# A change to a kernel

A Trainium2 kernel in raw Bass. Each change is traced through the code before it is run; then its result is given, and at the end why.

## The inputs

From the reference program:

~~~python
D_MODEL = 1024
BATCH = 1
SEQ = 1024
DEPTH = 1
N_MIXERS = 3
NORM_EPS = 1e-6
POOL_WINDOWS = (2, 4, 8, 16)
POOL_GROUPS = len(POOL_WINDOWS)
POOL_CH = D_MODEL // POOL_GROUPS
SCONV_WIDTH = 3
SSM_EXPAND = 2
SSM_D_INNER = SSM_EXPAND * D_MODEL
SSM_HEAD_DIM = 64
SSM_HEADS = SSM_D_INNER // SSM_HEAD_DIM
SSM_GROUPS = 4
SSM_STATE = 128
SSM_CONV_WIDTH = 4
SSM_CHUNK = 128
SSM_CONV_DIM = SSM_D_INNER + 2 * SSM_GROUPS * SSM_STATE
SSM_IN_DIM = SSM_D_INNER + SSM_CONV_DIM + SSM_HEADS
MOE_GROUPS = 4
MOE_EXPERTS_PER_GROUP = 8
MOE_EXPERTS = MOE_GROUPS * MOE_EXPERTS_PER_GROUP
MOE_TOP_K = 2
MOE_D_FF = 512
MOE_BLOCK = 128
N_POOL_LAYERS = len(range(0, DEPTH, N_MIXERS))
N_SCONV_LAYERS = len(range(1, DEPTH, N_MIXERS))
N_SSM_LAYERS = len(range(2, DEPTH, N_MIXERS))
kernel_name = "hybrid_pool_conv_ssd_hmoe"
_drawn_inputs = setup_inputs
def setup_inputs(seed: int = 0) -> dict:
    key = jax.random.key(seed)
    ks = jax.random.split(key, 24)
    f32 = jnp.float32
    d = D_MODEL
    def nrm(k, shape, fan_in):
        return jax.random.normal(k, shape, f32) * (fan_in ** -0.5)
    def gain(k, shape):
        return 1.0 + 0.05 * jax.random.normal(k, shape, f32)
    dt0 = jnp.exp(jax.random.uniform(ks[13], (N_SSM_LAYERS, SSM_HEADS), f32)
                  * (np.log(0.1) - np.log(0.001)) + np.log(0.001))
    dt_bias = dt0 + jnp.log(-jnp.expm1(-dt0))
    a_log = jnp.log(jax.random.uniform(ks[14], (N_SSM_LAYERS, SSM_HEADS), f32, 1.0, 16.0))
    return {
        "x": jax.random.normal(ks[0], (BATCH, SEQ, d), f32),
        "norm_mix": gain(ks[1], (DEPTH, d)),
        "norm_ffn": gain(ks[2], (DEPTH, d)),
        "norm_final": gain(ks[3], (d,)),
        "pool_w": nrm(ks[4], (N_POOL_LAYERS, POOL_GROUPS, POOL_CH, POOL_CH), POOL_CH),
        "pool_scale": gain(ks[5], (N_POOL_LAYERS, d)),
        "sconv_in_w": nrm(ks[6], (N_SCONV_LAYERS, d, 3 * d), d),
        "sconv_taps": nrm(ks[7], (N_SCONV_LAYERS, SCONV_WIDTH, d), SCONV_WIDTH),
        "sconv_out_w": nrm(ks[8], (N_SCONV_LAYERS, d, d), d),
        "ssm_in_w": nrm(ks[9], (N_SSM_LAYERS, d, SSM_IN_DIM), d),
        "ssm_conv_w": nrm(ks[10], (N_SSM_LAYERS, SSM_CONV_WIDTH, SSM_CONV_DIM), SSM_CONV_WIDTH),
        "ssm_conv_b": 0.01 * jax.random.normal(ks[11], (N_SSM_LAYERS, SSM_CONV_DIM), f32),
        "ssm_dt_bias": dt_bias,
        "ssm_a_log": a_log,
        "ssm_d": gain(ks[12], (N_SSM_LAYERS, SSM_HEADS)),
        "ssm_norm_w": gain(ks[15], (N_SSM_LAYERS, SSM_D_INNER)),
        "ssm_out_w": nrm(ks[16], (N_SSM_LAYERS, SSM_D_INNER, d), SSM_D_INNER),
        "router_group_w": nrm(ks[17], (DEPTH, d, MOE_GROUPS), d),
        "router_group_b": 0.01 * jax.random.normal(ks[18], (DEPTH, MOE_GROUPS), f32),
        "router_expert_w": nrm(ks[19], (DEPTH, d, MOE_EXPERTS), d),
        "router_expert_b": 0.01 * jax.random.normal(ks[20], (DEPTH, MOE_EXPERTS), f32),
        "expert_w_gu": nrm(ks[21], (DEPTH, MOE_EXPERTS, d, 2 * MOE_D_FF), d),
        "expert_w_down": nrm(ks[22], (DEPTH, MOE_EXPERTS, MOE_D_FF, d), MOE_D_FF),
    }
def setup_inputs(seed=0):
    import zlib
    import numpy as np
    out = dict(_drawn_inputs(seed))
    spreads = {}
    factors = {'router_group_b': 3.305, 'router_expert_b': 4.576}
    for name, (base, spread) in spreads.items():
        noise = np.random.default_rng([zlib.crc32(name.encode()), seed]).standard_normal(out[name].shape)
        drawn = base * np.exp(spread * noise) if base else spread * noise
        out[name] = __import__('jax').numpy.asarray(drawn.astype(out[name].dtype))
    for name, factor in factors.items():
        out[name] = (out[name] * factor).astype(out[name].dtype)
    return out
~~~

## The kernel

This version passes the check below. Parts that the changes do not touch are left out, as marked.

~~~python
from contextlib import ExitStack
import numpy as np
import concourse.bass as bass
from concourse import mybir
def hybrid_pool_moe(nc, x, norm_mix, norm_ffn, norm_final, pool_w, pool_scale,
                    w_rg, b_rg, w_re, b_re, w_gu, w_down, out):
    f32, f32r, bf16, f16 = mybir.dt.float32, mybir.dt.float32r, mybir.dt.bfloat16, mybir.dt.float16
    i32, u32 = mybir.dt.int32, mybir.dt.uint32
    ALU, ACT, AX = mybir.AluOpType, mybir.ActivationFunctionType, mybir.AxisListType.X
    P = 128
    TOKENS, D = x.shape[1], x.shape[2]
    TILES = TOKENS // P
    EPS = 1e-6
# ... lines 14 to 16 left out
    E = w_re.shape[2]
    NJ = E // NG
    NL = NG + E
    K = 2
    F = w_down.shape[2]
    KD, KF = D // P, F // P
    N = 512
    OVERFLOW, MORE = K * TOKENS // P + 2, TOKENS // P - 1
    BLOCKS = E + OVERFLOW + 1
    PAIR = 2 * D
# ... lines 27 to 30 left out
    H = P // 2
    FIRST_SMALL, LAST_SMALL, EVERY = 5, 27, 2
    SMALLS = (LAST_SMALL - FIRST_SMALL) // EVERY + 1
# ... lines 34 to 39 stand in the diff
    gu_rows = w_gu[0].rearrange("e (p k) f -> e p (k f)", k=KD)
    dn_rows = w_down[0].rearrange("e (p k) d -> e p (k d)", k=KF)
    x_rows = x[0]
    out_rows = out[0]
    normed = nc.dram_tensor("normed", [TOKENS, D], f32).ap()
    total = nc.dram_tensor("total", [TOKENS, D], f32).ap()
    ctx = ExitStack()
    with ctx:
        def sem(name):
            return ctx.enter_context(nc.semaphore(name))
        KB = 1024
# ... lines 51 to 53 left out
        def at(name, shape, dt, offset):
            return nc.alloc_sbuf_tensor_at(name, shape, dt, offset=base + offset)
        def small(name, shape, dt):
            return ctx.enter_context(nc.sbuf_tensor(name, shape, dt))
        SLOT = 4 * PAIR
        raw = [at(f"raw{q}", [P, PAIR], f32, q * SLOT) for q in range(RAW)]
        w_lo = [at(f"w_lo{q}", [P, PAIR], f32r, q * SLOT) for q in range(RAW)]
        HI = RAW * SLOT
        WORK = HI + SPLIT * SLOT
        NFIN = WORK + 32 * KB
        w_hi = at("w_hi", [P, SPLIT, PAIR], f32r, HI)
        nfin = at("nfin", [P, D], f32, NFIN)
        lower = at("lower", [P, D], f32, NFIN)
# ... lines 67 to 69 left out
        MIX, RES, RW = MIX_SLOT * SLOT, RES_SLOT * SLOT, RW_SLOT * SLOT
        res = at("res", [P, TILES, D], f32, RES)
        xg = at("xg", [P, XG, D], f32, WORK)
# ... lines 73 to 78 left out
        ysb = at("ysb", [P, D], f32, WORK + 28 * KB)
        kept_y = [at(f"kept_y{k}", [P, D], f32, WORK + (12 + 4 * k) * KB) for k in range(IN_BANKS)]
# ... lines 81 to 84 left out
        for m in range(MAIN):
            for _ in range(next((n for s, n in GIVEN.items() if m == s * PER_STEP - (PER_STEP - GU_PAIRS)), 0)):
                in_hi.append(in_raw.pop())
            r, h = (in_raw.index(min(in_raw)), in_hi.index(min(in_hi))) if m >= FIRST else (m % RAW, m % SPLIT)
# ... lines 89 to 95 left out
        end_raw = sorted(range(RAW - SPARE), key=lambda r: in_raw[r])[:TILES // 2 + 1]
        end_free = [in_raw[r] + 1 for r in end_raw]
# ... lines 98 to 104 stand in the diff
        pw_hi = at("pw_hi", [P, KD, 2 * P], f32r, MIX)
        pw_lo = at("pw_lo", [P, KD, 2 * P], f32r, MIX + 8 * KB)
        pt_hi = [at(f"pt_hi{n}", [P, KD, P], f32r, where) for n, where in enumerate((MIX + 16 * KB, WORK + 28 * KB))]
        pt_lo = [at(f"pt_lo{n}", [P, KD, P], f32r, where) for n, where in enumerate((MIX + 20 * KB, NFIN))]
        nx = at("nx", [P, 2, D], f32, WORK)
# ... lines 110 to 120 left out
        junk = at("junk", [P, D], bf16, WORK + 22 * KB)
        nf_all = at("nf_all", [P, D], f32, WORK + 24 * KB)
        pw_in = at("pw_in", [P, KD, 2 * P], f32, RW)
        pw = at("pw", [P, KD, 2 * P], f32, RW + 8 * KB)
        sc_row = at("sc_row", [1, D], f32, RW + 16 * KB)
# ... lines 126 to 184 left out
        room(6 * SLOT, 12 * SLOT)
# ... lines 186 to 202 left out
        pick = small("pick", [P, K, TILES, E], bf16)
        t8 = [small(f"t8_{n}", [P, TILES], f32) for n in range(8)]
        rank16 = small("rank16", [P, KT], f32)
        counts = small("counts", [P, E], f32)
        n_over_f = small("n_over_f", [P, 1], f32)
        ident = small("ident", [P, P], f32)
        bias = small("bias", [P, NL], f32)
        ss = small("ss", [P, TILES], f32)
        rs = small("rs", [P, TILES], f32)
        ss2 = small("ss2", [P, TILES], f32)
        rs2 = small("rs2", [P, TILES], f32)
        eps = small("eps", [P, 1], f32)
        gate = small("gate", [P, KT], f32)
        gate_part = small("gate_part", [P, 3, KT], bf16)
# ... lines 217 to 222 stand in the diff
        extra = small("extra", [P, E], f32)
        steps7 = small("steps7", [P, MORE], f32)
        dst_now = small("dst_now", [P, 1], i32)
        n_over = small("n_over", [P, 1], i32)
        psum = ctx.enter_context(nc.psum_tensor("psum", [P, 8, N], f32))
        bank = lambda b, n=1: psum[:, b:b + n, :].rearrange("p b n -> p (b n)")
        PT, PY, NXT, LG, MISC, SLOTS = bank(0, 2), bank(2, 2), bank(4, 2), bank(6), bank(7), bank(0)
        GU, Y, XT, HT = bank(0, 2), bank(2, 2), bank(4, 2), bank(6)
# ... lines 231 to 313 left out
        x_split = sem("x_split")
# ... lines 315 to 317 left out
        h_hi_done = sem("h_hi_done")
        h_split = sem("h_split")
        y_copied = sem("y_copied")
# ... lines 321 to 330 stand in the diff
        out_made = sem("out_made")
        out_stored = sem("out_stored")
        block = ctx.enter_context(nc.Block(no_gpsimd_drain=True))
        def expert(s):
            swapped = {0: E - 1, E - 1: 0, 3 * NJ - 1: E - LATE, E - LATE: 3 * NJ - 1}
# ... lines 336 to 338 left out
        def small_turn(q0, turn):
            return turn + (q0 - FIRST_SMALL) // EVERY
# ... lines 341 to 353 left out
        def lead(s):
            return min(4, 2 + max(0, s - (E - LATE - 1)))
# ... lines 356 to 363 left out
        def landed(q, turn):
# ... lines 365 to 375 left out
        def up_to(following, one, s, n):
            while following[0] < min(start(s) + n, MAIN):
                one(*place(following[0]))
# ... lines 379 to 384 stand in the diff
        def _(sp):
            def load_x(i):
# ... lines 387 to 393 left out
            sp.dma_start(nf_all[:], norm_ffn.to_broadcast([P, D])).then_inc(nf_in, 16)
# ... lines 395 to 412 left out
            def step(s, s0, turn):
# ... lines 414 to 417 left out
                for j in parts(s0):
                    if isinstance(s, int) and pair(s, j) == RW_SLOT:
                        sp.wait_ge(pw_split, 2)
                    if isinstance(s, int) and RES_SLOT <= pair(s, j) < MIX_SLOT:
                        for i in (2 * (pair(s, j) - RES_SLOT), 2 * (pair(s, j) - RES_SLOT) + 1):
                            sp.wait_ge(res_made, i + 1)
                            sp.dma_start(total[i * P:(i + 1) * P, :], res[:, i, :])\
# ... lines 425 to 437 left out
                    if before >= 0:
                        sp.wait_ge(raw_in[raw_of[before]], landed(before, turn))
# ... lines 440 to 442 left out
            sp.dma_start(nfin[:], norm_final.rearrange("(a d) -> a d", a=1).to_broadcast([P, D]))\
                .then_inc(nfin_in, 16)
            sp.wait_ge(over_made, 1)
            n = sp.value_load(n_over[0:1, 0:1], min_val=0, max_val=OVERFLOW)
            def finish(turn):
                for i in range(TILES):
                    sp.wait_ge(pair_used, end_free[i // 2])
                    sp.dma_start(end_tile(i), total[i * P:(i + 1) * P, :]).then_inc(y_in[i], 16)
                for i in range(TILES):
                    sp.wait_ge(out_made, turn * TILES + i + 1)
                    sp.dma_start(out_rows[i * P:(i + 1) * P, :], end_tile(i)).then_inc(out_stored, 16)
            sp.wait_ge(y_stored, 16 * (E - LATE))
            finish(0)
            with sp.If(n):
                sp.wait_ge(out_stored, 16 * TILES)
                sp.wait_ge(late_stored, 16 * LATE)
# ... lines 459 to 468 left out
                sp.wait_ge(y_stored, n * 16 + 16 * E)
# ... lines 470 to 473 left out
            sp.wait_ge(late_stored, 16 * LATE)
        @block.gpsimd
        def _(pool):
            chain = [0]
            def link(ins):
                chain[0] += 1
# ... lines 480 to 485 stand in the diff
            nc.gpsimd.memset(halo[:], 1.0)
            nc.gpsimd.iota(count0[:], [[0, NG]], base=1, channel_multiplier=1,
# ... lines 488 to 493 left out
            for g, w in enumerate(WINDOWS):
# ... lines 495 to 498 left out
            for g, w in enumerate(WINDOWS):
# ... lines 500 to 503 left out
            for g, w in enumerate(WINDOWS):
# ... lines 505 to 512 left out
            def tokens(where):
                return nc.gpsimd.iota(where, [[0, K], [P, TILES]], base=-TOKENS, channel_multiplier=1,
# ... lines 515 to 527 left out
            fixed = [expert(p) for p in range(HEAD)] + [expert(p) for p in range(E - LATE, E)]
            for n, e in enumerate(fixed):
# ... lines 530 to 537 left out
            nc.gpsimd.memset(want[:, E - LATE - 1:E - LATE], float(RANKED - 1))
            nc.gpsimd.iota(want[:, E - LATE:E], [[1, LATE]], base=RANKED + HEAD, channel_multiplier=0,
                           allow_small_or_imprecise_dtypes=True)
            nc.gpsimd.tensor_scalar(apart[:, 0:1], e_col[:], float(E), float(STATIC), ALU.is_ge, ALU.mult)
            nc.gpsimd.tensor_scalar(apart[:, 1:2], e_col[:], float(E), float(STATIC), ALU.is_lt, ALU.mult)
            nc.gpsimd.tensor_tensor(eye2[:], ident[:, 0:E], ident[:, E:2 * E], ALU.add).then_inc(sort_consts, 1)
# ... lines 544 to 551 left out
            def last_row(s, more):
                return TOKENS - 1 if isinstance(s, int) else pool.snap((s | (more * TOKENS - 1)) & (TOKENS - 1))
            def column(s):
                return slice(s, s + 1) if isinstance(s, int) else bass.ds(s, 1)
            def gather_rows(g, rows, most, slots=P):
                pool.indirect_dma_start(
                    out=xg[0:slots, g, :], out_offset=None, in_=normed[:, :],
                    in_offset=bass.IndirectOffsetOnAxis(ap=rows[0:slots].bitcast(u32), axis=0),
                    bounds_check=most, oob_is_err=False).then_inc(gathered[g], 16)
            def gather(s, g, copies, rows):
                nc.gpsimd.tensor_copy(src_now[:, g:g + 1], rows).then_inc(idx_now, 1)
                pool.wait_ge(idx_now, copies)
                gather_rows(g, src_now[:, g:g + 1], last_row(s, 1))
            def scatter_rows(rows, most, slots=P):
                pool.indirect_dma_start(
                    out=total[:, :], out_offset=bass.IndirectOffsetOnAxis(ap=rows[0:slots].bitcast(u32), axis=0),
                    in_=ysb[0:slots, :], in_offset=None, bounds_check=most, oob_is_err=False,
                    compute_op=ALU.add).then_inc(y_stored, 16)
# ... lines 570 to 573 left out
            def first_scatter():
# ... lines 575 to 577 left out
                pool.wait_ge(y_copied, 1)
                scatter_rows(dst_now[:], TOKENS - 1)
            def scatter(s):
                pool.wait_ge(y_stored, s * 16)
                pool.wait_ge(y_copied, s + 1)
                scatter_rows(src_all[:, column(s)], TOKENS - 1, H if is_small(s) else P)
            def further_scatter(s, copies):
                pool.wait_ge(y_stored, s * 16)
                put(column(s), copies)
                pool.wait_ge(y_copied, s - 1)
                scatter_rows(dst_now[:], last_row(s, 2))
            pool.wait_ge(tables_made, 1)
            for s in range(XG):
                gather_rows(s, src_all[:, column(expert(s))], TOKENS - 1)
            def step(s, s0, turn):
# ... lines 593 to 595 left out
                if s < E - XG:
# ... lines 597 to 599 left out
                    else:
                        gather_rows(s % XG, src_all[:, column(s + XG)], TOKENS - 1, H if is_small(s + XG) else P)
                if 1 < s <= E - LATE:
                    scatter(s - 1)
            main_steps(step)
            pool.wait_ge(over_made, 1)
            n = pool.value_load(n_over[0:1, 0:1], min_val=0, max_val=OVERFLOW)
            def late_rows(k):
# ... lines 608 to 616 stand in the diff
                pool.indirect_dma_start(out=out_rows[:, :], out_offset=late_rows(k), in_=late_tile(k),
                                        in_offset=None, bounds_check=TOKENS - 1, oob_is_err=False)\
                    .then_inc(late_stored, 16)
            with pool.If(n):
                pool.wait_ge(late_stored, 16 * LATE)
                pool.wait_ge(pair_used, MAIN)
                pool.wait_ge(y_copied, E - IN_BANKS)
# ... lines 624 to 632 stand in the diff
                nc.gpsimd.iota(over_iota[:], [[1, E]], base=0, channel_multiplier=0,
                               allow_small_or_imprecise_dtypes=True)
# ... lines 635 to 638 left out
                pool.wait_ge(over_tables, 1)
                with pool.Fori(0, n) as v:
# ... lines 641 to 646 stand in the diff
            def sum_squares(where, rows, i, sums):
                chain[0] += 1
                nc.scalar.activation(where, rows, ACT.Square, accum_out=sums[:, i:i + 1])\
                    .then_inc(act_step, 1)
            def root(i, sums, roots):
                act.wait_ge(act_step, chain[0])
                return nc.scalar.activation(roots[:, i:i + 1], sums[:, i:i + 1], ACT.Sqrt,
                                            scale=1.0 / D, bias=eps[:])
            def root_mean_square(where, rows, i, sums, roots):
                sum_squares(where, rows, i, sums)
                return root(i, sums, roots)
            def square(i):
                act.wait_ge(x_in[i], 16)
                root_mean_square(junk[:], res[:, i, :], i, ss, rs).then_inc(squares, 1)
            def split_x(i):
# ... lines 662 to 664 left out
                nc.scalar.activation(xs[0][:, i % XS, :], res[:, i, :], ACT.Identity,
                                     scale=rs[:, i:i + 1]).then_inc(xs_first, 1)
            def split_rest(i):
                act.wait_ge(rest_made, i + 1)
                nc.scalar.activation(xs[1][:, i % XS, :], x_rest[:], ACT.Copy).then_inc(xs_second, 1)
            def split_pooled(i):
# ... lines 671 to 673 left out
                nc.scalar.activation(pt_hi[i % 2][:].rearrange("p k t -> p (k t)"), PT, ACT.Copy)\
                    .then_inc(pt_hi_done, 1)
            def square_2(i):
                act.wait_ge(res_made, i + 1)
                root_mean_square(junk[:], res[:, i, :], i, ss2, rs2).then_inc(squares2, 1)
            def copy_turned(i):
# ... lines 680 to 682 left out
                nc.scalar.activation(nxT[:, i % 2, :, :].rearrange("p k t -> p (k t)"), NXT, ACT.Copy)\
                    .then_inc(nxT_copied, 1)
            def router_exps():
# ... lines 686 to 689 left out
                nc.scalar.activation(warm[:, 1:2], eps[:], ACT.Silu)
            def split_pair(s, s0, j, turn=0):
                q = raw_at(s0, j)
                act.wait_ge(raw_in[q], landed(pair(s0, j), turn))
# ... lines 694 to 697 left out
                nc.scalar.activation(hi_at(s0, j), raw[q][:], ACT.Copy).then_inc(hi_done, 1)
            act.wait_ge(consts, 1)
            nc.scalar.activation(root_of_eps[:], eps[:], ACT.Sqrt)
# ... lines 701 to 703 left out
            def split_pool_w(h):
                act.wait_ge(pw_made, h + 1)
                half = slice(h * KD // 2, (h + 1) * KD // 2)
                nc.scalar.activation(pw_hi[:, half, :], pw[:, half, :], ACT.Copy).then_inc(pw_hi_done, 1)
# ... lines 708 to 734 left out
            nc.scalar.activation(warm[:, 0:1], eps[:], ACT.Exp)
            def split_x_block(s, few=False):
                act.wait_ge(x_turned, s + 1)
                if few:
                    nc.scalar.activation(x_hi[:, :, 0:H], XT.rearrange("p (k t) -> p k t", k=KD)[:, :, 0:H],
                                         ACT.Copy).then_inc(x_hi_done, 1)
                else:
                    nc.scalar.activation(x_hi[:].rearrange("p k t -> p (k t)"), XT, ACT.Copy)\
                        .then_inc(x_hi_done, 1)
            def copy_lower(s, gu_end):
                act.wait_ge(pair_used, gu_end)
                act.wait_ge(hid_made, s)
                nc.scalar.activation(lower[0:H, :], GU[H:P, :], ACT.Copy).then_inc(lower_copied, 1)
            def split_first_x():
                for h, (turned, split) in enumerate(((half_x_turned, half_x_hi_done), (x_turned, x_hi_done))):
                    half = slice(h * KD // 2, (h + 1) * KD // 2)
                    act.wait_ge(turned, 1)
                    nc.scalar.activation(x0_hi[:, half, :].rearrange("p k t -> p (k t)"),
                                         XT[:, h * N:(h + 1) * N], ACT.Copy).then_inc(split, 1)
            def silu_block(s, gu_end, gu=GU):
# ... lines 755 to 757 left out
                nc.scalar.activation(silu[:], gu[:, 0:F], ACT.Silu).then_inc(silu_done, 1)
            def silu_of_sums(s, turn):
                act.wait_ge(summed, turn + 1)
                act.wait_ge(hid_made, s)
                nc.scalar.activation(silu[0:H, :], lower[0:H, 0:F], ACT.Silu).then_inc(silu_done, 1)
            def split_h_block(s, dn_end, turned=HT, hi=h_hi):
# ... lines 764 to 766 left out
                nc.scalar.activation(hi[:].rearrange("p k t -> p (k t)"), turned, ACT.Copy)\
                    .then_inc(h_hi_done, 1)
            def copy_y(gates, dn_end, stored, y=Y):
                act.wait_ge(pair_used, dn_end)
                if stored is not None:
                    act.wait_ge(y_stored, stored * 16)
                nc.scalar.activation(ysb[:], y, ACT.Identity, scale=gates).then_inc(y_copied, 1)
# ... lines 774 to 803 left out
            def step(s, s0, turn):
                if s < FREE_STEP:
                    early_step(s)
                    return
# ... lines 808 to 817 stand in the diff
                    up_to(split_next, split_pair, s, n + 1)
                    silu_of_sums(s - 1, small_turn(s - 1, 0))
                else:
# ... lines 821 to 831 left out
                if s == E - 1:
                    up_to(split_next, split_pair, s, 2 * PER_STEP)
                    act.wait_ge(pair_used, start(s))
                    act.wait_ge(y_stored, 16 * (E - LATE))
                    col = E - LATE
                    nc.scalar.activation(ysb[:], Y, ACT.Identity, scale=gate_all[:, col:col + 1])\
# ... lines 838 to 855 stand in the diff
                    kept = kept_y[k][:]
                    col = E - IN_BANKS + k
                    nc.scalar.activation(kept, y, ACT.Identity, scale=gate_all[:, col:col + 1]).then_inc(late_kept, 1)
                with act.Fori(0, n) as v:
                    first = v * PER_STEP + MAIN
                    def over_pair(j):
                        act.wait_ge(raw_in[j], v * 16 + 16 * (loads[j] + 1))
                        act.wait_ge(pair_used, first + (j - SPLIT + 1))
                        nc.scalar.activation(w_hi[:, j % SPLIT, :], raw[j][:], ACT.Copy)\
# ... lines 865 to 877 left out
        def _(dve):
            chain = [0]
            def link(ins):
                chain[0] += 1
                ins.then_inc(dve_step, 1)
                dve.wait_ge(dve_step, chain[0])
            V = nc.vector
            def scale_x(i):
                dve.wait_ge(squares, i + 1)
                V.reciprocal(rs[:, i:i + 1], rs[:, i:i + 1]).then_inc(scales, 1)
            def make_rest(i):
# ... lines 889 to 891 left out
                V.scalar_tensor_tensor(x_rest[:], res[:, i, :], rs[:, i:i + 1], xs[0][:, i % XS, :],
                                       ALU.mult, ALU.subtract).then_inc(rest_made, 1)
# ... lines 894 to 903 left out
            for g, w in enumerate(WINDOWS):
                last = V.tensor_scalar(count0[:, g:g + 1], count0[:, g:g + 1], float(w), None, ALU.min)
            link(last)
            for g, w in enumerate(WINDOWS):
                last = V.tensor_scalar(short0[:, g:g + 1], count0[:, g:g + 1], -1.0, float(w), ALU.mult, ALU.add)
            link(last)
            scale_x(0)
            for g, w in enumerate(WINDOWS):
                V.scalar_tensor_tensor(band0[:, g, :], ident[:], short0[:, g:g + 1], band[:, g, :],
                                       ALU.mult, ALU.add)
            make_rest(0)
            dve.wait_ge(nm_turned, 1)
            for g, w in enumerate(WINDOWS):
                last = V.tensor_scalar(nm[:, 2 * g:2 * g + 2], MISC[:, 2 * g:2 * g + 2], 1.0 / w, None,
                                       ALU.mult)
            link(last)
            def make_pool_w(h):
                for c in range(h * KD // 2, (h + 1) * KD // 2):
                    g = c // 2
                    last = V.scalar_tensor_tensor(pw[:, c, :], pw_in[:, c, :], nm[:, c:c + 1],
                                                  PY[:, g * 2 * P:(g + 1) * 2 * P], ALU.mult, ALU.mult)
# ... lines 925 to 952 left out
            def norm_2(m):
# ... lines 954 to 957 left out
                V.scalar_tensor_tensor(nx[:, m % 2, :], res[:, m, :], rs2[:, m:m + 1], nf_all[:],
                                       ALU.mult, ALU.mult).then_inc(nx_made, 1)
# ... lines 960 to 964 left out
            def take_logits(i0, i1, last_bank):
                n = i1 - i0
                i = slice(i0, i1)
                sums = last_bank[:, 0:n * NL].rearrange("p (i e) -> p i e", e=NL)
# ... lines 969 to 995 left out
            for i in range(TILES + 1):
# ... lines 997 to 1006 left out
                if i == 1:
# ... lines 1008 to 1010 left out
                    V.tensor_tensor(wr[:, :, NG:NL], wr_e[:].rearrange("p (k e) -> p k e", k=KD),
                                    bc(nf_cols[:], 2, [P, KD, E]), ALU.mult).then_inc(wr_made, 1)
# ... lines 1013 to 1047 left out
            def sort_experts():
                rows = slice(0, 2 * E)
# ... lines 1050 to 1104 left out
            def overflow_tables():
# ... lines 1106 to 1142 left out
                V.tensor_tensor(over_at[:], over_bin[:], bc(over_token[:], 2, bins), ALU.mult)
                for n in range(3):
                    V.tensor_tensor(over_gate[n][:], over_bin[:], bc(gate_part[:, n, :], 2, bins), ALU.mult)
# ... lines 1146 to 1149 left out
                V.tensor_scalar(src_all[:, E:E + OVERFLOW], OVER_SLOTS[:, 1:BINS], float(TOKENS), None, ALU.add)
                V.tensor_copy(gate_all[:, E:E + OVERFLOW], OVER_GATES[:, 1:BINS]).then_inc(over_tables, 1)
            def low_x(s, few=False):
                dve.wait_ge(x_hi_done, s + 1)
                if few:
                    V.tensor_tensor(x_hi[:, :, H:P], XT.rearrange("p (k t) -> p k t", k=KD)[:, :, 0:H],
                                    x_hi[:, :, 0:H].bitcast(f32), ALU.subtract).then_inc(x_split, 1)
                    return
                V.tensor_tensor(x_lo[:].rearrange("p k t -> p (k t)"), XT,
                                x_hi[:].rearrange("p k t -> p (k t)").bitcast(f32), ALU.subtract)\
                    .then_inc(x_split, 1)
            def low_first_x():
                for h, (done, split) in enumerate(((half_x_hi_done, half_x_split), (x_hi_done, x_split))):
                    half = slice(h * KD // 2, (h + 1) * KD // 2)
                    dve.wait_ge(done, 1)
                    V.tensor_tensor(x0_lo[:, half, :].rearrange("p k t -> p (k t)"), XT[:, h * N:(h + 1) * N],
                                    x0_hi[:, half, :].rearrange("p k t -> p (k t)").bitcast(f32), ALU.subtract)\
                        .then_inc(split, 1)
            def add_lower(turn):
                dve.wait_ge(lower_copied, turn + 1)
                V.tensor_tensor(lower[0:H, :], GU[0:H, :], lower[0:H, :], ALU.add).then_inc(summed, 1)
            def hidden_of_sums(s):
                dve.wait_ge(silu_done, s + 1)
                dve.wait_ge(hid_turned, s)
                V.tensor_tensor(hid[0:H, :], silu[0:H, :], lower[0:H, F:2 * F], ALU.mult).then_inc(hid_made, 1)
            def hidden(s, gu=GU):
# ... lines 1176 to 1178 left out
                V.tensor_tensor(hid[:], silu[:], gu[:, F:2 * F], ALU.mult).then_inc(hid_made, 1)
# ... lines 1180 to 1213 left out
            def step(s, s0, turn):
                if s < FREE_STEP:
                    early_step(s)
                    return
                n = lead(s) - 1
# ... lines 1219 to 1226 stand in the diff
                    low_x(s)
                    up_to(low_next, low_pair, s, n + 1)
                    hidden_of_sums(s - 1)
                else:
                    hidden(s - 1)
                    if s < E:
# ... lines 1233 to 1252 stand in the diff
                dve.wait_ge(pair_used, dn_end)
                V.scalar_tensor_tensor(late_tile(k), y, gate_all[:, col:col + 1], late_tile(k),
                                       ALU.mult, ALU.add).then_inc(late_sum, 1)
            low_next = [FIRST]
# ... lines 1257 to 1273 stand in the diff
                    def over_pair(j):
                        dve.wait_ge(hi_done, v * PER_STEP + (MAIN + j + 1))
                        V.tensor_tensor(w_lo[j][:], raw[j][:],
# ... lines 1277 to 1285 left out
                for i in range(TILES):
                    final_norm(i, 1)
        @block.tensor
        def _(pe):
# ... lines 1290 to 1297 left out
            def every(rows, k, c):
                return rows.rearrange("t (p k) -> t k p", k=k)[:, c, :]
            def pool_tile(i):
# ... lines 1301 to 1305 left out
                for c in range(KD):
# ... lines 1307 to 1310 left out
                    for n, (x, par, mask, c0, width) in enumerate(terms):
# ... lines 1312 to 1314 left out
            def mix_tile(i):
# ... lines 1316 to 1320 left out
                for g in range(NG):
                    terms = [(a, b, c) for c in (2 * g, 2 * g + 1)
                             for a, b in ((pt_hi[i % 2], pw_hi), (pt_hi[i % 2], pw_lo), (pt_lo[i % 2], pw_hi))]
                    for n, (a, b, c) in enumerate(terms):
# ... lines 1325 to 1334 left out
            def logits_tile(i):
# ... lines 1336 to 1338 left out
                sums = PT[:, 0:NL] if i == TILES - 1 else LG[:, i * NL:(i + 1) * NL]
                for c in range(KD):
                    last = mm(sums, nxT[:, i % 2, c, :], wr[:, c, :],
# ... lines 1342 to 1405 left out
            def place_tables():
                pe.wait_ge(both_copied, 1)
                small_cols = slice(FIRST_SMALL, LAST_SMALL + 1, EVERY)
                rows = slice(0, 2 * E)
# ... lines 1410 to 1412 left out
                mm(BOTH_SMALL, first, perm[rows, :, small_cols], start=True, stop=True).then_inc(placed, 1)
# ... lines 1414 to 1420 left out
            def turn_x(s, g, landed):
                pe.wait_ge(gathered[g], landed)
                if not (isinstance(s, int) and s == 0):
                    pe.wait_ge(x_split, s)
# ... lines 1425 to 1437 left out
            def gu_pair(s, j, q, b_hi, b_lo, few=False):
                if isinstance(s, int) and s == 0:
                    if j == 0:
                        pe.wait_ge(half_x_split, 1)
                    if j == GU_PAIRS // 2:
                        pe.wait_ge(x_split, 1)
# ... lines 1444 to 1446 left out
                if j == 0:
                    pe.wait_ge(x_split, s + 1)
# ... lines 1449 to 1457 left out
            def dn_pair(s, j, q, b_hi, b_lo, y=Y, copied=None, hi=h_hi, lo=h_lo):
                if j == 0:
                    pe.wait_ge(h_split, s + 1)
                    if not (isinstance(s, int) and s in (0, E - 1)):
                        pe.wait_ge(y_copied, s if copied is None else copied)
# ... lines 1463 to 1493 left out
            with pe.If(n):
                pe.wait_ge(over_rows, 1)
                pe.wait_ge(late_kept, IN_BANKS)
# ... lines 1497 to 1525 left out
~~~

## The check

Each version is built for the chip and then run in the instruction-level simulator with its race detector on. The run must end, and the outputs must be finite and agree with the reference within bounds. A version can fail by a data race, a semaphore race, a deadlock, NaN or inf, wrong values, a read of memory that it has not written, or a refusal by the build. The simulator fills memory that was never written with NaN and refuses most reads of bytes that still belong to an earlier tile. The race detector takes semaphore waits and drains, with what follows from them, as order. Queue order serves between TensorE's matmuls and transposes, except in the row-tile case below; on another engine it does not order a compute instruction's write after an earlier compute instruction's read, whatever the distance. It also counts as data races, when nothing orders them, two engines on one PSUM bank and 32-partition quadrant, reads included; two matmuls from different row tiles of one tiling mode into one bank and quadrant; and two Pool instructions in which different Q7 cores both read or both write the same 16 partitions, the cores being counted from each operand's start partition. A wait on an engine's compute instruction covers its earlier compute instructions. Most reads of SBUF or PSUM bytes last written under another tensor's name are refused, padding included.

## Change 1, to the kernel above

~~~diff
--- before.py
+++ after.py
@@ -34,6 +34,7 @@
     HEAD = 4
     RANKED = E - HEAD - 3
     LATE, IN_BANKS = 3, 2
+    END_EARLY = 4
     FREE_STEP = HEAD
     GIVEN = {HEAD: 2, E - 10: 2}
     SPARE = sum(GIVEN.values())
@@ -98,7 +99,7 @@
         END_H = end_raw[TILES // 2]
         h2_hi = at("h2_hi", [P, KF, P], f32r, END_H * SLOT)
         h2_lo = at("h2_lo", [P, KF, P], f32r, END_H * SLOT + 2 * KB)
-        end_junk = at("end_junk", [P, D], bf16, END_H * SLOT + 4 * KB)
+        end_junk = [at(f"end_junk{n}", [P, D], bf16, END_H * SLOT + (4 + 2 * n) * KB) for n in range(2)]
         XS = 3
         xs = [at(f"xs{n}", [P, XS, D], bf16, HI + n * XS * 2 * KB) for n in range(3)]
         x_rest = at("x_rest", [P, D], f32, HI + 3 * XS * 2 * KB)
@@ -217,6 +218,7 @@
         gate_all = small("gate_all", [P, BLOCKS], f32)
         gate_now = small("gate_now", [P, 1], f32)
         warm = small("warm", [P, 2], f32)
+        minus_half = small("minus_half", [P, 1], f32)
         src_all = small("src_all", [P, BLOCKS], i32)
         src_now = small("src_now", [P, XG], i32)
         order = small("order", [P, E], i32)
@@ -321,10 +323,12 @@
         y_stored = sem("y_stored")
         y_in = [sem(f"y_in{i}") for i in range(TILES)]
         nfin_in = sem("nfin_in")
-        squares3 = sem("squares3")
+        nfin_copied = sem("nfin_copied")
+        squared = sem("squared")
+        meant = sem("meant")
+        rooted = sem("rooted")
         late_in = [sem(f"late_in{k}") for k in range(LATE)]
         late_sum = sem("late_sum")
-        late_square = sem("late_square")
         late_made = sem("late_made")
         late_stored = sem("late_stored")
         late_kept = sem("late_kept")
@@ -379,6 +383,10 @@
                 following[0] += 1
         def late_tile(k):
             return xg[:, (E - LATE + k) % XG, :]
+        def whole_turn(i, turn):
+            return turn * (TILES + LATE) + i + (1 if i < END_EARLY or turn else 2)
+        def late_turn(k):
+            return TILES + k + 1 if k else END_EARLY + 1
         def end_tile(i):
             return raw[end_raw[i // 2]][:, (i % 2) * D:(i % 2 + 1) * D]
         @block.sync
@@ -480,6 +488,7 @@
                 ins.then_inc(consts, 1)
                 pool.wait_ge(consts, chain[0])
             nc.gpsimd.memset(eps[:], EPS)
+            nc.gpsimd.memset(minus_half[:], -0.5)
             nc.gpsimd.memset(ones_row[:], 1.0)
             nc.gpsimd.memset(ident[:], 0.0)
             nc.gpsimd.memset(band[:], 1.0)
@@ -608,9 +617,31 @@
                 return bass.IndirectOffsetOnAxis(ap=src_all[:, column(E - LATE + k)].bitcast(u32), axis=0)
             pool.wait_ge(x_turned, E)
             pool.wait_ge(y_stored, 16 * (E - LATE))
-            for k in range(LATE):
+            for k in range(1, LATE):
                 pool.indirect_dma_start(out=late_tile(k), out_offset=None, in_=total[:, :], in_offset=late_rows(k),
                                         bounds_check=TOKENS - 1, oob_is_err=False).then_inc(late_in[k], 16)
+            pool.wait_ge(y_copied, E - IN_BANKS)
+            pool.indirect_dma_start(out=ysb[:], out_offset=None, in_=total[:, :], in_offset=late_rows(0),
+                                    bounds_check=TOKENS - 1, oob_is_err=False,
+                                    compute_op=ALU.add).then_inc(late_in[0], 16)
+            def root(turn, sums, roots, i):
+                pool.wait_ge(squared, turn)
+                nc.gpsimd.tensor_scalar(sums[:, i:i + 1], sums[:, i:i + 1], 1.0 / D, EPS, ALU.mult, ALU.add)\
+                    .then_inc(meant, 1)
+                pool.wait_ge(meant, turn)
+                nc.gpsimd.tensor_tensor(roots[:, i:i + 1], sums[:, i:i + 1], minus_half[:], ALU.pow)\
+                    .then_inc(rooted, 1)
+            def final_root(i, turn):
+                root(whole_turn(i, turn), ss, rs, i)
+            def late_root(k):
+                root(late_turn(k), ss2, rs2, k)
+            for i in range(END_EARLY):
+                final_root(i, 0)
+            late_root(0)
+            for i in range(END_EARLY, TILES):
+                final_root(i, 0)
+            for k in range(1, LATE):
+                late_root(k)
             pool.wait_ge(out_stored, 16 * TILES)
             for k in range(LATE):
                 pool.wait_ge(late_made, k + 1)
@@ -624,9 +655,9 @@
                 for k, kept in enumerate((ysb[:], kept_y[0][:], kept_y[1][:])):
                     if k > 0:
                         pool.wait_ge(late_kept, k)
+                    how = {"compute_op": ALU.add} if k > 0 else {}
                     pool.indirect_dma_start(out=total[:, :], out_offset=late_rows(k), in_=kept, in_offset=None,
-                                            bounds_check=TOKENS - 1, oob_is_err=False,
-                                            compute_op=ALU.add).then_inc(y_stored, 16)
+                                            bounds_check=TOKENS - 1, oob_is_err=False, **how).then_inc(y_stored, 16)
                     pool.wait_ge(y_stored, 16 * (E - LATE + k + 1))
                 nc.gpsimd.iota(over_steps[:], [[P, MORE]], base=P, channel_multiplier=0,
                                allow_small_or_imprecise_dtypes=True)
@@ -641,6 +672,8 @@
                     pool.wait_ge(x_turned, v + E)
                     gather(v + E, 0, v * 2 + 3, src_all[:, column(v + E)])
                     further_scatter(v + E, v * 2 + 4)
+                for i in range(TILES):
+                    final_root(i, 1)
         @block.scalar
         def _(act):
             chain = [0]
@@ -808,10 +841,12 @@
                 n = lead(s)
                 up_to(split_next, split_pair, s, n)
                 if s == E:
+                    act.wait_ge(nfin_in, 16)
+                    act.wait_ge(x_split, E)
+                    nc.scalar.activation(XT, nfin[:], ACT.Copy).then_inc(nfin_copied, 1)
                     act.wait_ge(pair_used, end_free[TILES // 2])
                     for i in range(3):
                         final_square(i, 0)
-                    nc.scalar.activation(warm[:, 1:2], eps[:], ACT.Silu)
                 if is_small(s - 1):
                     copy_lower(s - 1, start(s - 1) + GU_PAIRS)
                     split_x_block(s)
@@ -838,18 +873,27 @@
                         .then_inc(y_copied, 1)
             def final_square(i, turn):
                 act.wait_ge(y_in[i], 16 * (turn + 1))
-                root_mean_square(end_junk[:], end_tile(i), i, ss, rs).then_inc(squares3, 1)
+                square_of(whole_turn(i, turn), end_tile(i), i, ss)
+            def square_of(turn, rows, i, sums):
+                if turn > 2:
+                    act.wait_ge(squared, turn - 2)
+                nc.scalar.activation(end_junk[turn % 2][:], rows, ACT.Square, accum_out=sums[:, i:i + 1])\
+                    .then_inc(squared, 1)
+            def late_square_of(k, rows):
+                if k == 0:
+                    act.wait_ge(late_in[0], 16)
+                else:
+                    act.wait_ge(late_sum, k)
+                square_of(late_turn(k), rows, k, ss2)
             split_next = [FIRST]
             main_steps(step)
             act.wait_ge(over_made, 1)
             n = act.value_load(n_over[0:1, 0:1], min_val=0, max_val=OVERFLOW)
-            def late_squares(k):
-                act.wait_ge(late_sum, k + 1)
-                root_mean_square(end_junk[:], late_tile(k), k, ss2, rs2).then_inc(late_square, 1)
-            for i in range(4, TILES):
+            late_square_of(0, ysb[:])
+            for i in range(END_EARLY, TILES):
                 final_square(i, 0)
-            for k in range(LATE):
-                late_squares(k)
+            for k in range(1, LATE):
+                late_square_of(k, late_tile(k))
             with act.If(n):
                 act.wait_ge(pair_used, MAIN)
                 for k, y in enumerate((Y, GU)):
@@ -1219,8 +1263,8 @@
                 up_to(low_next, low_pair, s, n)
                 if s == E:
                     up_to(low_next, low_pair, s, PER_STEP)
-                    dve.wait_ge(nfin_in, 16)
-                    for i in range(3):
+                    dve.wait_ge(nfin_copied, 1)
+                    for i in range(2):
                         final_norm(i, 0)
                 if is_small(s - 1):
                     add_lower(small_turn(s - 1, 0))
@@ -1233,20 +1277,18 @@
                         low_x(s, is_small(s))
                 up_to(low_next, low_pair, s, n + 3)
                 if s == E:
-                    late_add_copied()
-                    final_norm(3, 0)
+                    final_norm(2, 0)
                     low_h(s - 1, hi=h2_hi, lo=h2_lo)
                 else:
                     low_h(s - 1)
             def final_norm(i, turn):
-                dve.wait_ge(squares3, turn * TILES + i + 1)
-                link(V.reciprocal(rs[:, i:i + 1], rs[:, i:i + 1]))
-                V.scalar_tensor_tensor(end_tile(i), end_tile(i), rs[:, i:i + 1], nfin[:],
+                dve.wait_ge(rooted, whole_turn(i, turn))
+                V.scalar_tensor_tensor(end_tile(i), end_tile(i), rs[:, i:i + 1], nfin[:] if turn else XT,
                                        ALU.mult, ALU.mult).then_inc(out_made, 1)
-            def late_add_copied():
-                dve.wait_ge(late_in[0], 16)
-                dve.wait_ge(y_copied, E - IN_BANKS)
-                V.tensor_tensor(late_tile(0), ysb[:], late_tile(0), ALU.add).then_inc(late_sum, 1)
+            def late_norm(k, rows):
+                dve.wait_ge(rooted, late_turn(k))
+                V.scalar_tensor_tensor(late_tile(k), rows, rs2[:, k:k + 1], XT,
+                                       ALU.mult, ALU.mult).then_inc(late_made, 1)
             def late_add(k, y, dn_end):
                 col = E - LATE + k
                 dve.wait_ge(late_in[k], 16)
@@ -1257,17 +1299,15 @@
             main_steps(step)
             dve.wait_ge(over_made, 1)
             n = dve.value_load(n_over[0:1, 0:1], min_val=0, max_val=OVERFLOW)
-            def late_norm(k):
-                dve.wait_ge(late_square, k + 1)
-                link(V.reciprocal(rs2[:, k:k + 1], rs2[:, k:k + 1]))
-                V.scalar_tensor_tensor(late_tile(k), late_tile(k), rs2[:, k:k + 1], nfin[:],
-                                       ALU.mult, ALU.mult).then_inc(late_made, 1)
-            for i in range(4, TILES):
+            final_norm(3, 0)
+            late_norm(0, ysb[:])
+            for i in range(END_EARLY, TILES - 1):
                 final_norm(i, 0)
             late_add(1, Y, MAIN - GU_PAIRS // 2)
             late_add(2, GU, MAIN)
-            for k in range(LATE):
-                late_norm(k)
+            final_norm(TILES - 1, 0)
+            for k in range(1, LATE):
+                late_norm(k, late_tile(k))
             with dve.If(n):
                 overflow_tables()
                 with dve.Fori(0, n) as v:
~~~

### Trace

1. The diff in order.
   - Constants: `END_EARLY = 4`. `end_junk` becomes two bf16 buffers at `END_H * SLOT` + 4 KB and + 6 KB. New `minus_half` is [P,1] f32.
   - Semaphores: `squares3` and `late_square` go; `nfin_copied`, `squared`, `meant` and `rooted` come. Helpers `whole_turn` and `late_turn` are added.
   - Pool: memset of `minus_half`; late gathers for k=1,2 only; an accumulating gather into `ysb`; `root` on `ss`/`rs` and `ss2`/`rs2`; in the overflow branch, the first scatter of `ysb` becomes plain, and eight more roots follow the loop.
   - ACT: copies `nfin` into PSUM `XT` (banks 4 and 5), only squares now, and drops a warming Silu.
   - DVE: final norms read `XT`, wait on `rooted`, and are reordered. `late_add_copied` goes and `late_norm` moves.

2. Turn numbers, with TILES=8 and LATE=3. `whole_turn(i,0)` gives 1..4 for i=0..3 and 6..9 for i=4..7. `late_turn` gives 5, 10, 11. `whole_turn(i,1)` gives 12..19. ACT issues squares 0,1,2 at step E. The square for i=3 must stand in left-out lines, since both old and new tails start at 4. Then come late 0 (turn 5), i=4..7 (6..9), late 1 and 2 (10, 11). Pool's roots run 0..3, late 0, 4..7, late 1, 2: the same sequence. Each of `squared`, `meant`, `rooted` has one incrementing engine in order, so each value names one increment.

3. Junk buffers. SLOT is 4*2048 = 8 KB. h2_hi takes 0–2 KB, h2_lo 2–4, end_junk0 4–6, end_junk1 6–8: an exact fit. Is the slot an end tile? `end_tile` uses `end_raw[0..3]`, while `END_H` is `end_raw[4]`. It is free after `act.wait_ge(pair_used, end_free[TILES // 2])`. Turn 3 rewrites buffer 1 after `squared` 1, turn 19 after 17. No write overlaps an unfinished one.

4. `XT` as home for the gain: can ACT's write meet an earlier user? `act.wait_ge(x_split, E)` is met by DVE's `low_x(E-1)`, the last reader, which itself followed `x_hi_done` (ACT's read) and `x_turned` (PE's write). Outside the overflow branch, banks in use afterwards are GU 0–1, Y 2–3, HT 6. `low_h(s - 1, hi=h2_hi, lo=h2_lo)` overrides no turned bank. Left-out PE lines could hold other bank uses, but none is shown. The operands are f32, 1024 columns, two banks. The Trainium skill on PSUM allows 4-byte ScalarE writes and one PSUM tensor input per VectorE instruction; `scalar_tensor_tensor` here has SBUF rows and `XT` alone in PSUM.

5. Can the overflow path overwrite `XT` while a late norm reads it? `turn_x` for v+E waits on `gathered`, issued by Pool after `late_stored`, which followed `late_made` 3. All first-turn readers are done by then. Turn 1 uses `nfin[:]` instead; DVE's order after the nfin load comes through `nfin_copied`.

6. New wait of ACT on `nfin_in`: does it form a cycle? At step E-1 ACT runs `up_to(..., 2 * PER_STEP)`, capped at MAIN, so every weight pair has already landed and SP can reach the nfin load. Its own waits (lines 440–442) are left out; formerly DVE waited for it before `hidden(E-1)`, so it could not depend on that hidden block. A dependency on ACT's last silu is not shown. DVE at step E then needs `nfin_copied` before its final norms and its hidden block, and ACT needs only DVE's step E-1 for `x_split`.

7. First roots. `final_norm(0)` needs `rooted` 1, Pool's. Pool must first pass `x_turned` E, `y_stored` 16*29 and `y_copied` 30. The thirtieth copy is ACT's at s == E-1, before ACT's step E. The twenty-nine scatters are the first plus s=1..28. None needs DVE's step E, so Pool arrives. ACT's squares 0..2 then precede its silu, and DVE's norms 0 and 1 precede hidden, without a loop.

8. `ysb`. ACT writes all 128 rows, Pool waits `y_copied` 30, then the gather adds `total` rows. The Trainium skill on DMA puts accumulation on the GpSimd queue and warns against any other access meanwhile: ACT reads `ysb` only after `late_in[0]` 16, and the scatters into `total` have all completed. DVE's `late_norm(0)` reads it after `rooted` 5, which follows `squared` 5. Does `late_tile(0)` now hold unwritten data? `late_norm(0)` writes it whole under the `xg` name. Its former reader, PE's turn, precedes DVE by the `x_split` chain.

9. `root` on Pool. ACT's accumulated column is complete at `squared`; the in-place scale waits `meant` before the power reads it. `minus_half` is memset before a `link` wait that covers it. All operands are SBUF, f32, [P,1], start partition 0, so each Q7 core stays in its own partitions. (ss/D+EPS)^-0.5 equals the removed sqrt plus reciprocal. Does the build take `ALU.pow` in a Pool `tensor_tensor`? The Trainium skill does not say; nothing printed refuses it. Earlier DVE uses of `rs` and `rs2` are behind `x_split` E, then `squared`, so Pool's overwrite is ordered.

10. Tail on DVE: norms 3, late 0, 4, 5, 6, adds 1 and 2, norm 7, late 1, 2. `late_sum` now reaches 1 and 2; ACT waits k=1 and k=2, which match. Norm 7 needs `squared` 9, issued by ACT before it waits for `late_sum`. `out_made` still rises in tile order for SP, and `late_made` in k order for Pool.

11. Overflow. ACT's `kept_y` reads of Y and GU would share banks with DVE's late adds; ACT has waited `late_sum` 2, after both adds. Plain scatter of `ysb`: it holds total + y0, with no other write to `total` since the gather, so overwriting equals the old addition. k=1,2 then add after `y_stored`. SP's earlier loads are covered by `out_stored`. Roots 12..19 follow ACT's second squares; SP's reload waits for the scatters that Pool issues before these roots, so no cycle.

12. Weighing: every traced wait has its increment and every moved read has a writer. The riskiest new access is DVE and ACT on `XT`; `act.wait_ge(x_split, E)` with `nfin_copied` closes it. Remaining doubt is the Pool power operand, the accumulating gather into SBUF, and unseen lines 440–442 and PE's tail. The forecast is that the version passes.

Verdict before the run: it passes the check (chance of passing: 84 in 100).

### Result

The version passed the check. It also gave the right result on a Trainium2 chip.

## Why change 1 passed

A near version was refused by the build:

~~~text
ValueError: I-2406: Engine Pool is invalid for TensorScalarPtr instruction. Must be DVE. A scalar_tensor_tensor runs only on the Vector engine (DVE), and the compiler refuses the program. Use nc.vector.scalar_tensor_tensor
  line 1542, in kernel: hybrid_pool_moe(nc, *args, out)
  line 484, in hybrid_pool_moe: @block.gpsimd
  line 625, in _: nc.gpsimd.scalar_tensor_tensor(end_tile(i), end_tile(i), rs[:, i:i + 1], nfin[:],
~~~

From that version to this one (the hunks that bear on the fault; 13 others are left out):

~~~diff
--- before.py
+++ after.py
@@ -618,11 +618,29 @@
             pool.wait_ge(x_turned, E)
             pool.wait_ge(y_stored, 16 * (E - LATE))
-            for k in range(LATE):
+            for k in range(1, LATE):
                 pool.indirect_dma_start(out=late_tile(k), out_offset=None, in_=total[:, :], in_offset=late_rows(k),
                                         bounds_check=TOKENS - 1, oob_is_err=False).then_inc(late_in[k], 16)
-            for n, i in enumerate(ON_POOL):
-                pool.wait_ge(pool_inverse, n + 1)
-                nc.gpsimd.scalar_tensor_tensor(end_tile(i), end_tile(i), rs[:, i:i + 1], nfin[:],
-                                               ALU.mult, ALU.mult).then_inc(pool_out_made, 1)
+            pool.wait_ge(y_copied, E - IN_BANKS)
+            pool.indirect_dma_start(out=ysb[:], out_offset=None, in_=total[:, :], in_offset=late_rows(0),
+                                    bounds_check=TOKENS - 1, oob_is_err=False,
+                                    compute_op=ALU.add).then_inc(late_in[0], 16)
+            def root(turn, sums, roots, i):
+                pool.wait_ge(squared, turn)
+                nc.gpsimd.tensor_scalar(sums[:, i:i + 1], sums[:, i:i + 1], 1.0 / D, EPS, ALU.mult, ALU.add)\
+                    .then_inc(meant, 1)
+                pool.wait_ge(meant, turn)
+                nc.gpsimd.tensor_tensor(roots[:, i:i + 1], sums[:, i:i + 1], minus_half[:], ALU.pow)\
+                    .then_inc(rooted, 1)
+            def final_root(i, turn):
+                root(whole_turn(i, turn), ss, rs, i)
+            def late_root(k):
+                root(late_turn(k), ss2, rs2, k)
+            for i in range(END_EARLY):
+                final_root(i, 0)
+            late_root(0)
+            for i in range(END_EARLY, TILES):
+                final_root(i, 0)
+            for k in range(1, LATE):
+                late_root(k)
             pool.wait_ge(out_stored, 16 * TILES)
             for k in range(LATE):
@@ -1250,21 +1278,16 @@
                 up_to(low_next, low_pair, s, n + 3)
                 if s == E:
-                    late_add_copied()
-                    final_norm(3, 0)
+                    final_norm(2, 0)
                     low_h(s - 1, hi=h2_hi, lo=h2_lo)
                 else:
                     low_h(s - 1)
             def final_norm(i, turn):
-                dve.wait_ge(squares3, turn * TILES + i + 1)
-                if turn == 0 and i in ON_POOL:
-                    V.reciprocal(rs[:, i:i + 1], rs[:, i:i + 1]).then_inc(pool_inverse, 1)
-                    return
-                link(V.reciprocal(rs[:, i:i + 1], rs[:, i:i + 1]))
+                dve.wait_ge(rooted, whole_turn(i, turn))
                 V.scalar_tensor_tensor(end_tile(i), end_tile(i), rs[:, i:i + 1], nfin[:] if turn else XT,
                                        ALU.mult, ALU.mult).then_inc(out_made, 1)
-            def late_add_copied():
-                dve.wait_ge(late_in[0], 16)
-                dve.wait_ge(y_copied, E - IN_BANKS)
-                V.tensor_tensor(late_tile(0), ysb[:], late_tile(0), ALU.add).then_inc(late_sum, 1)
+            def late_norm(k, rows):
+                dve.wait_ge(rooted, late_turn(k))
+                V.scalar_tensor_tensor(late_tile(k), rows, rs2[:, k:k + 1], XT,
+                                       ALU.mult, ALU.mult).then_inc(late_made, 1)
             def late_add(k, y, dn_end):
                 col = E - LATE + k
~~~

The likeliest break was an instruction its engine does not take, because this change gives the Pool engine arithmetic for the final norms. The near version issued `nc.gpsimd.scalar_tensor_tensor(end_tile(i), end_tile(i), rs[:, i:i + 1], nfin[:],` for the tiles in `ON_POOL`. The build answered `Engine Pool is invalid for TensorScalarPtr instruction. Must be DVE` and pointed at that line. The rule comes from the message: `scalar_tensor_tensor` runs only on the Vector engine.

Here Pool makes only the [P,1] factor. It runs `nc.gpsimd.tensor_scalar` with the immediates `1.0 / D, EPS`, then `nc.gpsimd.tensor_tensor(roots[:, i:i + 1], sums[:, i:i + 1], minus_half[:], ALU.pow)`. The kernel before the change already ran Pool `tensor_scalar` with immediates on `apart`. The full-width product stays on DVE as `V.scalar_tensor_tensor(end_tile(i), end_tile(i), rs[:, i:i + 1], nfin[:] if turn else XT,`.

Order holds through `dve.wait_ge(rooted, whole_turn(i, turn))`. ACT's copy into the PSUM area `XT` is held by `act.wait_ge(x_split, E)`, and DVE's reads by `dve.wait_ge(nfin_copied, 1)`. The near version's refusal tests none of these waits; dropping one was not run.

The trace in hindsight. Step 9 decided it: it listed Pool's new operands as SBUF, f32, [P,1] and named the Pool `ALU.pow` as the open doubt. The pass and the chip run settle that doubt, and the accumulating gather into `ysb` as well. 

Step 2 (the square of i=3), step 4 (PE's bank use), step 6 (SP's waits before the `nfin` load) and step 11 (the second squares) rest on left-out lines. Step 9's `link` wait for `minus_half` likewise sees only the definition of `link`, not the calls. Step 9 did not ask which instruction kinds Pool refuses; the near message shows that this was the live risk.

To carry over. When a change moves part of a norm to Pool, check the kind of each Pool instruction, not just its operands: by the message `scalar_tensor_tensor` is refused there, while this version's immediate `tensor_scalar` and `tensor_tensor` with `ALU.pow` built and ran.
